# Transformer layer with modulated attention mixer and routed mixture of experts

A Trainium2 kernel in raw Bass, and a series of changes to it. Each change is traced through the code, then its result is given.

The kernel runs an adaptive modulation, an attention and spatial-gating mixer, and a top-4 mixture of 32 experts over 256 tokens, one instruction stream per engine, ordered across engines only by semaphores. In the expert phase each task gathers up to 64 tokens, and each turn multiplies eight gate and up units of task X while the four down chunks of task X - 1 are worked off. The sync engine streams weights through eight raw slots, twelve loads a turn; the scalar engine makes a rounded part in hi and the vector engine the remainder in lo. Gate and up sums use PSUM banks 0 and 1, down sums banks 2 to 5, and banks 6 and 7 are shared by gather, turn_gate_up, scatter and turn_weights. Counts such as unit_used, lo_ready, hsel_lo, down_used and landed say when a slot, part or bank may be reused.

## The inputs

The reference program's inputs, by name, type and shape:

~~~text
x: float32 [1, 256, 2048]
c: float32 [1, 2048]
w_ada: float32 [1, 2048, 12288]
b_ada: float32 [1, 12288]
w_in: float32 [1, 2048, 9224]
b_f: float32 [1, 8]
sgu_ln_g: float32 [1, 8, 128]
spatial_w: float32 [1, 8, 128, 128]
spatial_b: float32 [1, 8, 128]
w_proj_a: float32 [1, 1024, 2048]
w_proj_b: float32 [1, 1024, 2048]
w_o: float32 [1, 2048, 2048]
ln1_g: float32 [1, 2048]
ln1_b: float32 [1, 2048]
router_w: float32 [1, 2048, 32]
router_b: float32 [1, 32]
w_gate: float32 [1, 32, 2048, 512]
b_gate: float32 [1, 32, 512]
w_up: float32 [1, 32, 2048, 512]
b_up: float32 [1, 32, 512]
w_down: float32 [1, 32, 512, 2048]
b_down: float32 [1, 32, 2048]
ln2_g: float32 [1, 2048]
ln2_b: float32 [1, 2048]
~~~

## The kernel

This version passes the check below. Parts that the changes do not touch are left out, as marked.

~~~python
from contextlib import ExitStack
import concourse.bass as bass
from concourse import mybir
F32 = mybir.dt.float32
F32R = mybir.dt.float32r
I32 = mybir.dt.int32
U32 = mybir.dt.uint32
ALU = mybir.AluOpType
ACT = mybir.ActivationFunctionType
AX = mybir.AxisListType
P = 128
D = 2048
SEQ = 256
TB = SEQ // P
KD = D // P
AW = 1024
HEADS = 8
E = 32
TOPK = 4
FE = 512
FC = FE // P
ALPHA = 2.0 ** 0.25
EPS = 1e-5
LIMIT = 7.0
SWI = 1.702
NEG = -1e30
SCALE = P ** -0.5
COLS = 512
SLOTS = 64
OVER = SEQ // SLOTS - 1
EXTRA = 16
TASKS = E + EXTRA
GA = 10
GG = 8
F_COL = GA * COLS
RAW_SLOTS = 6
EXP_SLOTS = 8
HI_SLOTS = 4
LO_SLOTS = 4
GU = 8
TURN = GU + FC
KPU = 4
PAIRS = E // 2
KB = 1024
U_, V_, Q_, K_, VB_ = 0, AW, 2 * AW, 3 * AW, 4 * AW
NADA1 = 2 * KD
NPROJ = D // COLS
def layer(nc, A, mod_dram, out):
    ctx = ExitStack()
    with ctx:
        def sem(name):
            return ctx.enter_context(nc.semaphore(name))
        room = 207 * KB + 512
        ctx.enter_context(nc.sbuf_tensor("arena", [P, room // 4], F32))
        base = nc.sbuf_base - room
        cursor = [0]
        def place(name, shape, dt=F32, at=None):
            size = 4
            for n in shape[1:]:
                size *= n
            size = (size + 31) // 32 * 32
            if at is None:
                at = cursor[0]
                cursor[0] += size
            assert at + size <= room, (name, at + size, room)
            return nc.alloc_sbuf_tensor_at(name, shape, dt, offset=base + at)
        raw = [place(f"raw{s}", [P, KPU, COLS]) for s in range(RAW_SLOTS)]
        x = place("x", [P, TB, D])
        ident = place("ident", [P, P])
        ones = place("ones", [P, P])
        tri_incl = place("tri_incl", [P, P])
        tri_excl = place("tri_excl", [P, P])
        twin = place("twin", [P, SLOTS])
        slot_i = place("slot_i", [P, SLOTS], I32)
        slot_id = place("slot_id", [P, SLOTS])
        expert_i = place("expert_i", [P, E], I32)
        expert_id = place("expert_id", [P, E])
        bgu = place("bgu", [P, E, 2 * FC])
        pos1 = place("pos1", [P, TB, TASKS])
        comb = place("comb", [P, TB, TASKS])
        st = place("st", [P, 16, 6])
        mv = place("mv", [P, 16, 2])
        rstd = place("rstd", [P, 16])
        expert96_i = place("expert96_i", [OVER * E, 1], I32)
        expert96 = place("expert96", [OVER * E, 1])
        least96 = place("least96", [OVER * E, 1])
        task_i = place("task_i", [1, TASKS], I32)
        turns_i = place("turns_i", [1, 1], I32)
        turns_f = place("turns_f", [1, 1])
        rb_row = place("rb_row", [1, E])
        phase = cursor[0]
        hT = place("hT", [P, KD, SEQ])
        zA = place("zA", [P, TB, F_COL])
        zG = place("zG", [P, TB, GG * COLS])
        acc = place("acc", [P, 4, D])
        tmp = place("tmp", [P, 2, 1536])
        condT = place("condT", [P, KD])
        bada2 = place("bada2", [64, P])
        modrow = place("modrow", [64, P])
        modcol = place("modcol", [P, 64])
        mod1 = place("mod1", [P, 2 * KD])
        badaT = place("badaT", [P, 2 * KD])
        bsT = place("bsT", [P, HEADS])
        wf = place("wf", [P, KD, HEADS])
        bf_row = place("bf_row", [1, HEADS])
        lf = place("lf", [P, TB * HEADS])
        lt = place("lt", [P, TB * HEADS])
        cum = place("cum", [P, TB * HEADS])
        mx = place("mx", [P, 2, 8])
        sums = place("sums", [P, 8])
        cT = place("cT", [P, 2, KD])
        o_hT = phase
        o_zA = o_hT + 16 * KB
        o_zG = o_zA + 40 * KB
        o_acc = o_zG + 32 * KB
        o_tmp = o_acc + 32 * KB
        o_end = o_tmp + 12 * KB
        acc1 = place("acc1", [P, 2, D], at=o_zG)
        mask3 = place("mask3", [P, 3, P])
        cumT = place("cumT", [HEADS, SEQ])
        probs = tmp[:, 1, :].rearrange("p (h c) -> p h c", h=4)
        probsT = tmp[:, 0, :].rearrange("p (h c) -> p h c", h=4)
        wsT = tmp[:, 0, 0:HEADS * P].rearrange("p (g t) -> p g t", g=HEADS)
# ... lines 124 to 162 left out
        gate_up_T = gu_sb[:, 0, :]
        act = place("act", [P, FC * SLOTS], at=o_hT + 132 * KB)
        sel = place("sel", [P, TB, SLOTS], at=o_hT + 133 * KB)
        selw = place("selw", [P, TB, P], at=o_hT + 133 * KB + 512)
        selwT = place("selwT", [P, SEQ], at=o_hT + 134 * KB + 512)
        g2_row, ln2g, ln2b = [place(f"row_{n}", [P, D], at=o_hT + (32 + 8 * i) * KB) for i, n in enumerate(["g2", "ln2g", "ln2b"])]
        bank = ctx.enter_context(nc.psum_tensor("bank", [P, 8, COLS], F32))
# ... lines 170 to 266 left out
        hsel_hi = sem("hsel_hi")
        hsel_lo = sem("hsel_lo")
        gu_copied = sem("gu_copied")
        tsum_done = sem("tsum_done")
# ... lines 271 to 286 left out
        NCONST = 10
        n_rows = 7
        def ada_unit(k, j):
            return A["w_ada"][0, bass.ts(k, P), j * D:(j + 1) * D]
        def win_unit(g, u, gates=False):
            col = g * COLS + (HEADS if gates else 0)
            return A["w_in"][0, u * COLS:(u + 1) * COLS, bass.ds(col, COLS)].rearrange("(k p) f -> p k f", p=P)
        def square_unit(w, n, u):
            return w[0, u * COLS:(u + 1) * COLS, n * COLS:(n + 1) * COLS].rearrange("(k p) f -> p k f", p=P)
        def gu_unit(e, i):
            w = A["w_gate"] if i % 2 == 0 else A["w_up"]
            r = (i // 2) * KPU * P
            return w[0, e, r:r + KPU * P, :].rearrange("(k p) f -> p k f", p=P)
        def down_unit(e, c):
            return A["w_down"][0, e, c * P:(c + 1) * P, :].rearrange("p (n f) -> p n f", n=KPU)
        def flat(slot):
            return slot[:, :, :].rearrange("p k f -> p (k f)")
        MAIN_FILLS = NADA1 // RAW_SLOTS
        ADA_FILLS = NADA1 // RAW_SLOTS + 1
        PLAN = {0: (0, 4), 1: (0, 5), 2: (-1, 0), 3: (0, 6), 4: (0, 7), 5: (-1, 1),
                6: (1, 0), 7: (1, 1), 8: (-1, 2), 9: (1, 2), 10: (1, 3), 11: (-1, 3)}
        LAST_PLAN = {0: (0, 4), 1: (0, 5), 2: (-1, 0), 3: (0, 6), 4: (0, 7), 5: (-1, 1), 6: (-1, 2), 7: (-1, 3)}
        TAIL_DOWN = [8, 9, 10, 11]
        LO_BEHIND = {0: 0, 2: 1, 3: 2, 5: 3, 6: 4, 8: 5, 9: 6, 11: 7}
        DOWN_BEHIND = {1: -3, 4: -2, 7: -1, 10: 0}
        def place_of(plan, unit):
            return [j for j, u in plan.items() if u == unit][0]
        EXP_FILLS = [ADA_FILLS + 2 * KD] * 2 + [MAIN_FILLS + GA + GG + 2 * NPROJ] * 4 + [0] * 2
        GM = GA + GG
        block = ctx.enter_context(nc.Block())
        @block.sync
        def _(sp):
            def ada1_load(i, m):
                sp.dma_start(flat(raw[m]), ada_unit(3 * i + m // 2, m % 2)).then_inc(landed[m], 16)
# ... lines 321 to 329 left out
            def mixer_loads(g, gates, ada):
                first = isinstance(g, int) and g == 0
                for u in range(4):
                    if first:
                        sp.wait_ge(ada1_done, NADA1 - RAW_SLOTS + u + 1)
                    else:
                        sp.wait_ge(main_used, 4 * g + u - 3)
                    sp.dma_start(raw[2 + u][:, :, :], win_unit(g, u, gates)).then_inc(landed[2 + u], 16)
                    if ada:
                        j = u
                        if first and j < 2:
                            sp.wait_ge(ada1_done, NADA1 - 1 + j)
                        else:
                            sp.wait_ge(ada2_done, 4 * g + j - 1)
                        sp.dma_start(flat(raw[j % 2]), ada_unit(g, 2 + j)).then_inc(landed[j % 2], 16)
# ... lines 345 to 349 left out
            for n in range(NPROJ):
                for u in range(4):
                    sp.wait_ge(main_used, 4 * (GM + n) + u - 3)
                    w = A["w_proj_a"] if u < 2 else A["w_proj_b"]
                    sp.dma_start(raw[2 + u][:, :, :], square_unit(w, n, u % 2)).then_inc(landed[2 + u], 16)
            for n in range(NPROJ):
# ... lines 356 to 358 left out
            def task_load(s, src):
                sp.dma_start(raw[s][:, :, :], src).then_inc(landed[s], 16)
# ... lines 361 to 372 left out
            def expert_of(X):
                return sp.value_load(task_i[0:1, bass.ds(X, 1)], min_val=0, max_val=E - 1)
            def await_slot(X, j):
                if j in DOWN_BEHIND:
                    sp.wait_ge(down_used, X * FC + (DOWN_BEHIND[j] + 1))
                else:
                    sp.wait_ge(lo_ready, X * GU + LO_BEHIND[j])
            def turn_loads(X, m, plan):
                experts = {k: expert_of(X + k) for k in sorted({k for k, _ in plan.values()})}
                for j, (k, i) in plan.items():
                    await_slot(X, j)
                    if (k == -1 and i == 0) or (k == 1 and i < 2):
                        sp.sem_inc(loads_begun, 1)
                    task_load((TURN * (m + 1) + j) % EXP_SLOTS, down_unit(experts[k], i) if k == -1 else gu_unit(experts[k], i))
            sp.wait_ge(tables_done, 1)
            turns = sp.value_load(turns_i[0:1, 0:1], min_val=PAIRS - 1, max_val=PAIRS - 1 + EXTRA // 2)
# ... lines 389 to 394 left out
            for c, j in enumerate(TAIL_DOWN):
                await_slot(last, j)
                if c == 0:
                    sp.sem_inc(loads_begun, 1)
                task_load((TURN + j) % EXP_SLOTS, down_unit(e, c))
            sp.wait_ge(unit_used, last * GU + GU)
            for name, dst, src in [("g2", g2_row, mod_dram[3 * KD:4 * KD, :].rearrange("k c -> (k c)")),
# ... lines 402 to 408 left out
        def _(pool):
            steps = [0]
            def chain(ins):
                steps[0] += 1
                ins.then_inc(pool_step, 1)
                pool.wait_ge(pool_step, steps[0])
            def keep(t, op, base, partition, pattern, fill=0.0):
                return pool.affine_select(out=t, in_=t, compare_op=op, fill=fill, base=base, pattern=pattern,
                                          channel_multiplier=partition)
            pool.memset(acc1[:, :, :], 0.0).then_inc(acc1_zeroed, 1)
            chain(pool.memset(ident[:, :], 0.0))
            keep(ident[:, :], ALU.not_equal, 0, 1, [[-1, P]], 1.0).then_inc(consts_made, 1)
            pool.memset(ones[:, :], 1.0).then_inc(consts_made, 1)
            chain(pool.memset(tri_incl[:, :], 1.0))
            keep(tri_incl[:, :], ALU.is_ge, 0, -1, [[1, P]]).then_inc(consts_made, 1)
# ... lines 424 to 463 left out
        def _(pe):
            def T(dst, src, rows=P):
                return pe.transpose(dst, src, ident[0:rows, 0:rows])
# ... lines 467 to 489 left out
            for j in range(2):
                for k in range(KD):
                    last = pe.matmul(bank[:, 0, j * KD + k:j * KD + k + 1], acc1[:, j, k * P:(k + 1) * P], ones[:, 0:1],
                                     start=True, stop=True)
            last.then_inc(ada1_cols, 1)
            def main_unit(G, u):
                pe.wait_ge(landed[2 + u], (G + MAIN_FILLS + 1) * 16)
# ... lines 497 to 507 left out
            def win_group(G, parity):
                if not (isinstance(G, int) and G < 2):
                    pe.wait_ge(z_copied, G * 2 - 2)
                group(G, hT, [2 * parity, 2 * parity + 1])
# ... lines 512 to 518 left out
            for tb in range(TB):
                for k in range(KD):
                    pe.matmul(bank[:, 4, tb * HEADS:(tb + 1) * HEADS], hT[:, k, tb * P:(tb + 1) * P], wf[:, k, :],
                              start=(k == 0), stop=False)
                last = pe.matmul(bank[:, 4, tb * HEADS:(tb + 1) * HEADS], ones[0:1, :], bf_row[:, :], start=False, stop=True)
            last.then_inc(f_done, 1)
            def qkT(half):
# ... lines 526 to 536 left out
            def sgu():
                pe.wait_ge(vn_done, 2 * TB)
                pe.wait_ge(ws_masked, HEADS)
                pe.wait_ge(qkT_copied, 2 * HEADS)
                for g in range(HEADS):
                    pe.matmul(bank[:, 4 + g // 2, (g % 2) * SEQ:(g % 2 + 1) * SEQ], wsT[:, g, :],
                              zA[:, 0:TB, V_ + g * P:V_ + (g + 1) * P], start=True, stop=True).then_inc(sgu_done, 1)
            def cumulate():
# ... lines 545 to 547 left out
                pe.matmul(bank[:, 4, 0:HEADS], tri_incl[:, :], l0, start=True, stop=True)
                pe.matmul(bank[:, 4, HEADS:2 * HEADS], ones[:, :], l0, start=True, stop=False)
                pe.matmul(bank[:, 4, HEADS:2 * HEADS], tri_incl[:, :], l1, start=False, stop=True)
                pe.matmul(bank[0:HEADS, 5, 0:P], l0, tri_incl[:, :], start=True, stop=True)
                pe.matmul(bank[0:HEADS, 5, P:SEQ], l0, ones[:, :], start=True, stop=False)
                pe.matmul(bank[0:HEADS, 5, P:SEQ], l1, tri_incl[:, :], start=False, stop=True).then_inc(cum_done, 1)
            def scores(half):
# ... lines 555 to 566 left out
            def probsT_of(half):
                for hh in range(4):
                    pe.wait_ge(probs_done, 4 * half + hh + 1)
                    for b in range(3):
                        last = T(bank[:, 4 + hh, b * P:(b + 1) * P], probs[:, hh, b * P:(b + 1) * P])
                    last.then_inc(pT_done, 1)
# ... lines 573 to 580 left out
            def yaT():
                pe.wait_ge(z_copied, 2 * GM)
                for b in range(4):
                    for i in range(4):
                        tb, c = i // 2, 2 * b + i % 2
                        last = T(bank[:, b, i * P:(i + 1) * P], zA[:, tb, U_ + c * P:U_ + (c + 1) * P])
                    last.then_inc(yaT_done, 1)
# ... lines 588 to 596 left out
            for j in range(4):
                for k in range(KD):
                    last = pe.matmul(bank[:, 7, j * KD + k:j * KD + k + 1], acc[:, j, k * P:(k + 1) * P], ones[:, 0:1],
                                     start=True, stop=True)
            last.then_inc(cols2_done, 1)
            def project(n):
# ... lines 603 to 609 left out
                for u in range(4):
                    main_unit(GM + n, u)
                    off = V_ if u < 2 else Q_
                    for tb in range(TB):
                        for kk in range(KPU):
# ... lines 615 to 651 left out
            for tb in range(TB):
                for k in range(KD):
                    pe.matmul(bank[:, 0, tb * E:(tb + 1) * E], h2T[:, k, tb * P:(tb + 1) * P], rw[:, k, :],
                              start=(k == 0), stop=False)
                last = pe.matmul(bank[:, 0, tb * E:(tb + 1) * E], ones[0:1, :], rb_row[:, :], start=False, stop=True)
            last.then_inc(logit_done, 1)
            pe.wait_ge(mask_done, 2)
            pe.matmul(bank[:, 1, 0:E], tri_excl[:, :], mask[:, 0, :], start=True, stop=True)
            pe.matmul(bank[:, 1, E:2 * E], ones[:, :], mask[:, 0, :], start=True, stop=False)
            pe.matmul(bank[:, 1, E:2 * E], tri_excl[:, :], mask[:, 1, :], start=False, stop=True).then_inc(pos_done, 1)
            pe.wait_ge(over_masked, 1)
            for tb in range(TB):
                last = pe.matmul(bank[0:N96, 3, 0:1], mask96[:, tb, :], ones[:, 0:1], start=(tb == 0), stop=(tb == TB - 1))
            last.then_inc(over_counted, 1)
            pe.wait_ge(comb_done, 2)
# ... lines 667 to 669 left out
            def gather(X):
                pe.wait_ge(sel_ready, X + 1)
                for c in range(KD):
                    for tb in range(TB):
                        last = pe.matmul(bank[:, 6 + c // 8, (c % 8) * SLOTS:(c % 8 + 1) * SLOTS], h2[:, tb, c * P:(c + 1) * P],
                                         sel[:, tb, :], start=(tb == 0), stop=(tb == 1))
                    if c % 8 == 7:
                        last.then_inc(gathered, 1)
            gather(0)
            pe.wait_ge(over_flagged, 1)
            pe.matmul(bank[0:N96, 3, 32:33], tri_incl[0:N96, 0:N96], flag96[:, :], start=True, stop=True)
            pe.matmul(bank[0:1, 3, 64:65], flag96[:, :], ones[0:N96, 0:1], start=True, stop=True).then_inc(over_ranked, 1)
            pe.wait_ge(over_tabled, 2)
            for i in range(2 * TB):
# ... lines 684 to 691 left out
            last.then_inc(over_spread, 1)
            def gate_and_up(X, i):
                if i == 0:
                    pe.wait_ge(hsel_lo, X * 2 + 1)
                if i == GU // 2:
                    pe.wait_ge(hsel_lo, X * 2 + 2)
                pe.wait_ge(lo_ready, X * GU + (i + 1))
                for kk in range(KPU):
                    for part in (hi[i % HI_SLOTS], lo[i % LO_SLOTS]):
                        last = pe.matmul(bank[:, i % 2, :], hsel[:, (i // 2) * KPU + kk, :], part[:, kk, :],
                                         start=(i < 2 and kk == 0 and part is hi[i % HI_SLOTS]),
                                         stop=(i >= GU - 2 and kk == KPU - 1 and part is lo[i % LO_SLOTS]))
                last.then_inc(unit_used, 1)
            def turn_gate_up(X):
                pe.wait_ge(gu_copied, X * 2 + 2)
                for c in range(2 * FC):
                    last = pe.matmul(bank[:, 6, c * SLOTS:(c + 1) * SLOTS], gu_sb[:, c // FC, (c % FC) * P:(c % FC + 1) * P],
                                     twin[:, :], start=True, stop=True)
                last.then_inc(tsum_done, 1)
            def scatter(q, pieces):
                for i in pieces:
                    tb, n = i // 4, i % 4
                    if i >= 2:
                        pe.wait_ge(scatter_added, q * 8 + (i - 1))
                    pe.matmul(bank[:, 7 if i % 2 == 0 else 6, :], selwT[:, tb * P:(tb + 1) * P],
                              y[:, n * COLS:(n + 1) * COLS], start=True, stop=True).then_inc(scattered, 1)
            def turn_weights(q):
                pe.wait_ge(selw_ready, q + 1)
                for tb in range(TB):
                    last = T(bank[:, 7, tb * P:(tb + 1) * P], selw[:, tb, :])
                last.then_inc(selwT_done, 1)
            def down(X, q, off, c):
                if c == 0:
                    pe.wait_ge(act_ready, X)
                    pe.wait_ge(y_filled, X * 4)
                s = off % EXP_SLOTS
                pe.wait_ge(landed[s], (q * 3 + (off // EXP_SLOTS + EXP_FILLS[s] + 1)) * 16)
                for n in range(4):
                    last = pe.matmul(bank[0:SLOTS, 2 + n, :], act[:, c * SLOTS:(c + 1) * SLOTS],
                                     raw[s][:, n, :], start=(c == 0), stop=(c == FC - 1))
                last.then_inc(down_used, 1)
            def turn(X, q, m, plan, last=False):
                offs = [TURN * (m + 1) + place_of(plan, (-1, c)) for c in range(FC)]
                gate_and_up(X, 0)
                turn_gate_up(X - 1)
                gate_and_up(X, 1)
                gate_and_up(X, 2)
                pe.wait_ge(hsel_lo, X * 2 + 2)
                if m == 0:
                    pe.wait_ge(y_filled, X * 4)
                    pe.wait_ge(selwT_filled, q + 1)
                    scatter(q, [0])
                    pe.wait_ge(biased, X)
                    scatter(q, [1])
                else:
                    turn_weights(q)
                gate_and_up(X, 3)
                if m == 0:
                    scatter(q, [2, 3])
                down(X, q, offs[0], 0)
                gate_and_up(X, 4)
                if m == 0:
                    scatter(q, [4, 5])
                down(X, q, offs[1], 1)
                if m == 0:
                    scatter(q, [6, 7])
                gate_and_up(X, 5)
                gate_and_up(X, 6)
                if not last:
                    if m == 0:
                        pe.wait_ge(scatter_added, q * 8 + 8)
                    else:
                        pe.wait_ge(selwT_filled, q + 2)
                    gather(X + 1)
                down(X, q, offs[2], 2)
                gate_and_up(X, 7)
                down(X, q, offs[3], 3)
            pe.sem_inc(down_used, FC)
            pe.wait_ge(tables_done, 1)
            pe.wait_ge(combT_copied, 1)
            pe.wait_ge(row_in["bdown"], 16)
            for i in range(GU):
                tb, n = i // 4, i % 4
                gate_and_up(0, i)
                if i >= 2:
                    pe.wait_ge(bias_copied, i - 1)
                pe.matmul(bank[:, 4 + i % 2, :], combT[:, tb * P:(tb + 1) * P],
                          bdown[:, n * COLS:(n + 1) * COLS], start=True, stop=True).then_inc(bias_done, 1)
                if i == GU - 2:
                    gather(1)
            pe.wait_ge(bias_copied, GU)
            turns = pe.value_load(turns_i[0:1, 0:1], min_val=PAIRS - 1, max_val=PAIRS - 1 + EXTRA // 2)
            with pe.Fori(0, turns) as q:
                for m in range(2):
                    turn(q * 2 + (m + 1), q, m, PLAN)
            last_task = turns * 2 + 1
            turn(last_task, turns, 0, LAST_PLAN, last=True)
            pe.wait_ge(scatter_added, turns * 8 + 8)
            turn_gate_up(last_task)
            turn_weights(turns)
            for c in range(FC):
                down(last_task + 1, turns, TURN + TAIL_DOWN[c], c)
            pe.wait_ge(y_filled, last_task * 4 + 8)
            pe.wait_ge(selwT_filled, turns + 2)
            pe.wait_ge(biased, last_task + 1)
            scatter(turns + 1, range(8))
        @block.scalar
        def _(act_):
            def copy(dst, src, **k):
                return act_.activation(dst, src, ACT.Copy, **k)
# ... lines 802 to 814 left out
            copy(cT[:, 0, :], bank[:, 0, 0:KD]).then_inc(sig_c, 1)
            act_.activation(cT[:, 1, :], bank[:, 0, 0:KD], ACT.Sigmoid).then_inc(sig_c, 1)
            act_.wait_ge(rowsT_done, 1)
            copy(wsT[:, 0:4, :], bank[:, 2, :]).then_inc(rowsT_copied, 1)
# ... lines 819 to 826 left out
            def z_out(G, parity, dst, func):
                act_.wait_ge(main_used, G * 4 + 4)
                for tb in range(TB):
                    act_.activation(dst(tb), bank[:, 2 * parity + tb, :], func).then_inc(z_copied, 1)
            def zA_cols(G):
                return lambda tb: zA[:, tb, bass.ds(G * COLS, COLS)]
            with act_.Fori(0, 2) as i:
                for parity in range(2):
                    G = i * 2 + parity
# ... lines 836 to 840 left out
            with act_.Fori(3, 5) as i:
                for parity in range(2):
                    G = i * 2 + parity
# ... lines 844 to 850 left out
            def gate_out(G):
                z_out(G, G % 2, lambda tb: zG[:, tb, (G - GA) * COLS:(G - GA + 1) * COLS], ACT.Sigmoid)
            def qkT_out(half):
                for h in range(4 * half, 4 * half + 4):
                    act_.wait_ge(qkT_done, h + 1)
                    copy(zA[:, 0:TB, Q_ + h * P:Q_ + (h + 1) * P], bank[:, 4 + h % 4, 0:SEQ].rearrange("p (t c) -> p t c", t=TB),
                         scale=SCALE).then_inc(qkT_copied, 1)
                    copy(zA[:, 0:TB, K_ + h * P:K_ + (h + 1) * P], bank[:, 4 + h % 4, SEQ:2 * SEQ].rearrange("p (t c) -> p t c", t=TB)
                         ).then_inc(qkT_copied, 1)
            def cum_out():
                act_.wait_ge(cum_done, 1)
                copy(cum[:, :], bank[:, 4, 0:2 * HEADS]).then_inc(cum_copied, 1)
                copy(cumT[:, :], bank[0:HEADS, 5, 0:SEQ], scale=-1.0).then_inc(cum_copied, 1)
            def exps(half):
                act_.wait_ge(max_done, half + 1)
                for hh in range(4):
                    act_.activation(probs[:, hh, 0:P], probs[:, hh, 0:P], ACT.Exp, bias=mx[:, 1, 2 * hh:2 * hh + 1],
                                    accum_out=sums[:, 2 * hh:2 * hh + 1]).then_inc(exp_done, 1)
                    act_.activation(probs[:, hh, P:3 * P], probs[:, hh, P:3 * P], ACT.Exp, bias=mx[:, 1, 2 * hh + 1:2 * hh + 2],
                                    accum_out=sums[:, 2 * hh + 1:2 * hh + 2]).then_inc(exp_done, 1)
            def pT_out(half):
                for hh in range(4):
                    act_.wait_ge(pT_done, 4 * half + hh + 1)
                    copy(probsT[:, hh, :], bank[:, 4 + hh, 0:3 * P]).then_inc(pT_copied, 1)
            def oT_out(half):
                for h in range(4 * half, 4 * half + 4):
                    act_.wait_ge(oT_done, h + 1)
                    copy(zA[:, 0:TB, Q_ + h * P:Q_ + (h + 1) * P],
                         bank[:, 4 + h % 4, 0:SEQ].rearrange("p (t c) -> p t c", t=TB)).then_inc(oT_copied, 1)
            def yaT_out():
                for b in range(4):
                    act_.wait_ge(yaT_done, b + 1)
                    copy(zA[:, 0:TB, V_ + 2 * b * P:V_ + 2 * (b + 1) * P],
                         bank[:, b, :].rearrange("p (t c) -> p t c", t=TB)).then_inc(yaT_copied, 1)
# ... lines 885 to 914 left out
            def hi_part(X, i, off, q=0):
                s = off % EXP_SLOTS
                act_.wait_ge(landed[s], (q * 3 + (off // EXP_SLOTS + EXP_FILLS[s] + 1)) * 16)
                if not (isinstance(X, int) and X == 0 and i < HI_SLOTS):
                    act_.wait_ge(unit_used, X * GU + (i + 1 - HI_SLOTS))
                copy(hi[i % HI_SLOTS][:, :, :], raw[s][:, :, :]).then_inc(hi_ready, 1)
# ... lines 921 to 925 left out
                                accum_out=tops[:, 2 + tb:3 + tb]).then_inc(topw_done, 1)
            act_.wait_ge(combT_done, 1)
            copy(combT[:, :], bank[0:E, 2, 0:SEQ]).then_inc(combT_copied, 1)
            def tokens_hi(X):
                for b in range(2):
                    act_.wait_ge(gathered, X * 2 + (b + 1))
                    copy(hsel[:, 8 * b:8 * b + 8, 0:SLOTS], bank[:, 6 + b, :].rearrange("p (c s) -> p c s", s=SLOTS)
                         ).then_inc(hsel_hi, 1)
            def rows_of(X, i):
                act_.wait_ge(unit_used, X * GU + (GU - 1 + i))
                copy(gu_sb[:, i, :], bank[:, i, :]).then_inc(gu_copied, 1)
            def sigmoid(X):
                act_.wait_ge(gate_ready, X + 1)
                act_.activation(act[:, :], gate_up_T[:, 0:FC * SLOTS], ACT.Sigmoid, scale=SWI).then_inc(sig_ready, 1)
            def weights_out(q):
                act_.wait_ge(selwT_done, q + 1)
                copy(selwT[:, :], bank[:, 7, 0:SEQ]).then_inc(selwT_filled, 1)
            def rows_down(X, half):
                act_.wait_ge(down_used, X * FC + FC)
                for n in range(4):
                    copy(y[half * SLOTS:(half + 1) * SLOTS, n * COLS:(n + 1) * COLS],
                         bank[0:SLOTS, 2 + n, :]).then_inc(y_filled, 1)
            def turn(X, q, m, plan, last=False):
                def own(i):
                    hi_part(X, i, TURN * (m + 1) + place_of(plan, (0, i)), q)
                def ahead(i):
                    if not last:
                        hi_part(X + 1, i, TURN * (m + 1) + place_of(plan, (1, i)), q)
                own(4)
                sigmoid(X - 1)
                own(5)
                own(6)
                if m == 1:
                    weights_out(q)
                own(7)
                for i in range(3):
                    ahead(i)
                act_.wait_ge(act_ready, X)
                rows_of(X, 0)
                rows_of(X, 1)
                if not last:
                    tokens_hi(X + 1)
                ahead(3)
                rows_down(X, m)
            for i in range(1, HI_SLOTS):
                hi_part(0, i, i)
            tokens_hi(0)
            for i in range(HI_SLOTS, GU):
                hi_part(0, i, i)
            for i in range(3):
                hi_part(1, i, GU + i)
            rows_of(0, 0)
            rows_of(0, 1)
            tokens_hi(1)
            hi_part(1, 3, GU + 3)
            act_.wait_ge(tables_done, 1)
            turns = act_.value_load(turns_i[0:1, 0:1], min_val=PAIRS - 1, max_val=PAIRS - 1 + EXTRA // 2)
            with act_.Fori(0, turns) as q:
                for m in range(2):
                    turn(q * 2 + (m + 1), q, m, PLAN)
            last_task = turns * 2 + 1
            turn(last_task, turns, 0, LAST_PLAN, last=True)
            sigmoid(last_task)
            weights_out(turns)
            rows_down(last_task + 1, 1)
            for tb in range(TB):
                act_.wait_ge(var2, tb + 1)
                act_.activation(rstd[:, tb:tb + 1], mv[:, tb, 1:2], ACT.Sqrt).then_inc(std2, 1)
        @block.vector
        def _(dve):
            steps = [0]
            def chain(ins):
                steps[0] += 1
                ins.then_inc(dve_step, 1)
                dve.wait_ge(dve_step, steps[0])
            dve.wait_ge(sig_c, 2)
            chain(dve.tensor_tensor(condT[:, :], cT[:, 0, :], cT[:, 1, :], ALU.mult))
            dve.wait_ge(acc1_zeroed, 1)
            def add_unit(dst, slot, k, done):
                return dve.scalar_tensor_tensor(out=dst, in0=flat(slot), scalar=condT[:, k], in1=dst,
                                                op0=ALU.mult, op1=ALU.add).then_inc(done, 1)
            def ada1(i, m):
                n = i * RAW_SLOTS + m
                if not (isinstance(n, int) and n < 2):
                    dve.wait_ge(ada1_done, n - 1)
                dve.wait_ge(landed[m], (i + 1) * 16)
                add_unit(acc1[:, m % 2, :], raw[m], bass.ds(i * 3 + m // 2, 1), ada1_done)
            for m in range(RAW_SLOTS):
# ... lines 1014 to 1029 left out
            def ada2(k):
                for j in range(4):
                    if not (isinstance(k, int) and k == 0):
                        dve.wait_ge(ada2_done, k * 4 + j - 3)
                    dve.wait_ge(landed[j % 2], (k * 2 + j // 2 + ADA_FILLS + 1) * 16)
                    add_unit(acc[:, j, :], raw[j % 2], bass.ds(k, 1), ada2_done)
# ... lines 1036 to 1069 left out
            def gate_u():
                for g in range(HEADS):
                    dve.wait_ge(sgu_done, g + 1 if g % 2 else g + 2)
                    u = zA[:, 0:TB, U_ + g * P:U_ + (g + 1) * P]
                    dve.scalar_tensor_tensor(out=u, in0=bank[:, 4 + g // 2, (g % 2) * SEQ:(g % 2 + 1) * SEQ].rearrange("p (t c) -> p t c", t=TB),
                                             scalar=bsT[:, g:g + 1], in1=u, op0=ALU.add, op1=ALU.mult).then_inc(ya_done, 1)
# ... lines 1076 to 1091 left out
            def normalise(half):
                dve.wait_ge(exp_done, 8 * (half + 1))
                chain(dve.reciprocal(sums[:, :], sums[:, :]))
                for hh in range(4):
                    dve.tensor_scalar(probs[:, hh, 0:P], probs[:, hh, 0:P], sums[:, 2 * hh:2 * hh + 1], None, ALU.mult)
                    dve.tensor_scalar(probs[:, hh, P:3 * P], probs[:, hh, P:3 * P], sums[:, 2 * hh + 1:2 * hh + 2], None,
                                      ALU.mult).then_inc(probs_done, 1)
# ... lines 1099 to 1134 left out
            def norm_stats(t, tb, var):
                for i in range(4):
                    ins = dve.bn_stats(st[:, 4 * tb + i, :], t[:, tb, i * COLS:(i + 1) * COLS])
                chain(ins)
                chain(dve.bn_aggr(mv[:, tb, :], st[:, 4 * tb:4 * tb + 4, :].rearrange("p a b -> p (a b)")))
                dve.tensor_scalar(mv[:, tb, 1:2], mv[:, tb, 1:2], EPS, None, ALU.add).then_inc(var, 1)
            def norm_apply(t, tb, std, gain, bias):
                dve.wait_ge(std, tb + 1)
                row = t[:, tb, :]
                chain(dve.reciprocal(rstd[:, tb:tb + 1], rstd[:, tb:tb + 1]))
                chain(dve.tensor_scalar(row, row, mv[:, tb, 0:1], rstd[:, tb:tb + 1], ALU.subtract, ALU.mult))
                chain(dve.tensor_tensor(row, row, gain[:, :], ALU.mult))
                return dve.tensor_tensor(row, row, bias[:, :], ALU.add)
# ... lines 1148 to 1160 left out
            for tb in range(TB):
# ... lines 1162 to 1168 left out
                for i in range(TOPK):
                    hot = expert_id[:, :], topf[:, tb, i:i + 1]
                    if i == 0:
                        chain(dve.tensor_scalar(mask[:, tb, :], *hot, None, ALU.is_equal))
                        chain(dve.tensor_scalar(comb[:, tb, 0:E], *hot, topw[:, tb, 0:1], ALU.is_equal, ALU.mult))
                    else:
                        chain(dve.tensor_scalar(onehot[:, :], *hot, None, ALU.is_equal))
                        chain(dve.tensor_tensor(mask[:, tb, :], mask[:, tb, :], onehot[:, :], ALU.add))
# ... lines 1177 to 1180 left out
            def select(X):
                for tb in range(TB):
                    ins = dve.tensor_scalar(sel[:, tb, :], slot_id[:, :], pos1[:, tb, bass.ds(X, 1)], None, ALU.is_equal)
                ins.then_inc(sel_ready, 1)
            def thrice(t):
                return t.unsqueeze(1).to_broadcast([P, OVER, E])
# ... lines 1187 to 1217 left out
            def select_weighted(X, q):
                dve.wait_ge(selwT_filled, q + 1)
                for j in range(2):
                    for tb in range(TB):
                        ins = dve.tensor_scalar(selw[:, tb, j * SLOTS:(j + 1) * SLOTS], slot_id[:, :], pos1[:, tb, bass.ds(X + j, 1)],
                                                comb[:, tb, bass.ds(X + j, 1)], ALU.is_equal, ALU.mult)
                ins.then_inc(selw_ready, 1)
            def lo_part(X, i, off):
                dve.wait_ge(hi_ready, X * GU + (i + 1))
                dve.tensor_tensor(lo[i % LO_SLOTS][:, :, :], raw[off % EXP_SLOTS][:, :, :], hi[i % HI_SLOTS][:, :, :].bitcast(F32),
                                  ALU.subtract).then_inc(lo_ready, 1)
            def tokens_lo(X):
                for b in range(2):
                    dve.wait_ge(hsel_hi, X * 2 + (b + 1))
                    dve.tensor_tensor(hsel[:, 8 * b:8 * b + 8, SLOTS:P], bank[:, 6 + b, :].rearrange("p (c s) -> p c s", s=SLOTS),
                                      hsel[:, 8 * b:8 * b + 8, 0:SLOTS].bitcast(F32), ALU.subtract).then_inc(hsel_lo, 1)
            def add_back(q, pieces=range(8)):
                for i in pieces:
                    tb, n = i // 4, i % 4
                    dve.wait_ge(scattered, q * 8 + (i + 1))
                    o = out_acc[:, tb, n * COLS:(n + 1) * COLS]
                    dve.tensor_tensor(o, o, bank[:, 7 if i % 2 == 0 else 6, :], ALU.add).then_inc(scatter_added, 1)
            def activate(X, e):
                g, u = gate_up_T[:, 0:FC * SLOTS], gate_up_T[:, FC * SLOTS:2 * FC * SLOTS]
                bias = bgu[:, bass.ds(e, 1), :].rearrange("p a c -> p (a c)").unsqueeze(2).to_broadcast([P, 2 * FC, SLOTS])
                dve.wait_ge(tsum_done, X + 1)
                dve.tensor_tensor(gate_up_T.rearrange("p (c s) -> p c s", s=SLOTS),
                                  bank[:, 6, :].rearrange("p (c s) -> p c s", s=SLOTS), bias, ALU.add).then_inc(biased, 1)
                dve.wait_ge(biased, X + 1)
                dve.tensor_scalar(g, g, LIMIT, None, ALU.min).then_inc(gate_ready, 1)
                dve.tensor_scalar(u, u, LIMIT, -LIMIT, ALU.min, ALU.max).then_inc(up_ready, 1)
                dve.wait_ge(gate_ready, X + 1)
                dve.wait_ge(up_ready, X + 1)
                dve.scalar_tensor_tensor(out=u, in0=u, scalar=1.0, in1=g, op0=ALU.add, op1=ALU.mult).then_inc(gate_up, 1)
                dve.wait_ge(sig_ready, X + 1)
                dve.wait_ge(gate_up, X + 1)
                dve.tensor_tensor(act[:, :], u, act[:, :], ALU.mult).then_inc(act_ready, 1)
            def turn(X, q, m, plan, e, last=False):
                def own(i):
                    lo_part(X, i, TURN * (m + 1) + place_of(plan, (0, i)))
                own(4)
                activate(X - 1, e)
                own(5)
                if not last:
                    dve.wait_ge(gathered, X * 2 + 2)
                    select(X + 1)
                if m == 1:
                    select_weighted(X - 2, q)
                if m == 0:
                    add_back(q, [0, 1])
                own(6)
                if m == 0:
                    add_back(q, [2, 3])
                own(7)
                if m == 0:
                    add_back(q, range(4, 8))
                if not last:
                    for i in range(3):
                        lo_part(X + 1, i, TURN * (m + 1) + place_of(plan, (1, i)))
                    tokens_lo(X + 1)
                    lo_part(X + 1, 3, TURN * (m + 1) + place_of(plan, (1, 3)))
            dve.wait_ge(tables_done, 1)
            tokens_lo(0)
            for i in range(LO_SLOTS):
                lo_part(0, i, i)
            select(1)
            for i in range(GU):
                tb, n = i // 4, i % 4
                if i < LO_SLOTS:
                    lo_part(0, LO_SLOTS + i, LO_SLOTS + i)
                dve.wait_ge(bias_done, i + 1)
                dve.tensor_copy(out_acc[:, tb, n * COLS:(n + 1) * COLS], bank[:, 4 + i % 2, :]).then_inc(bias_copied, 1)
            for i in range(3):
                lo_part(1, i, GU + i)
            tokens_lo(1)
            lo_part(1, 3, GU + 3)
            turns = dve.value_load(turns_i[0:1, 0:1], min_val=PAIRS - 1, max_val=PAIRS - 1 + EXTRA // 2)
            with dve.Fori(0, turns) as q:
                for m in range(2):
                    X = q * 2 + (m + 1)
                    e = dve.value_load(task_i[0:1, bass.ds(X - 1, 1)], min_val=0, max_val=E - 1)
                    turn(X, q, m, PLAN, e)
            last_task = turns * 2 + 1
            e = dve.value_load(task_i[0:1, bass.ds(last_task - 1, 1)], min_val=0, max_val=E - 1)
            turn(last_task, turns, 0, LAST_PLAN, e, last=True)
            select_weighted(last_task - 1, turns)
            e = dve.value_load(task_i[0:1, bass.ds(last_task, 1)], min_val=0, max_val=E - 1)
            activate(last_task, e)
            add_back(turns + 1)
            dve.wait_ge(scatter_added, turns * 8 + 16)
            for name in ("g2", "ln2g", "ln2b"):
# ... lines 1309 to 1316 left out
_INS = ['x', 'c', 'w_ada', 'b_ada', 'w_in', 'b_f', 'sgu_ln_g', 'spatial_w', 'spatial_b', 'w_proj_a', 'w_proj_b', 'w_o',
        'ln1_g', 'ln1_b', 'router_w', 'router_b', 'w_gate', 'b_gate', 'w_up', 'b_up', 'w_down', 'b_down', 'ln2_g', 'ln2_b']
def kernel(**inputs):
# ... lines 1320 to 1324 left out
    for name in _INS:
        a = np.ascontiguousarray(inputs[name])
        arrays[f"in_{name}"] = a
        args[name] = nc.dram_tensor(f"in_{name}", a.shape, mybir.dt.from_np(a.dtype), kind="ExternalInput").ap()
    out = nc.dram_tensor("out_0", (1, SEQ, D), F32, kind="ExternalOutput").ap()
    mod_dram = nc.dram_tensor("mod_rows", (4 * KD, P), F32).ap()
# ... lines 1331 to 1334 left out
~~~

## The check

Each version is built for the chip and then run in the instruction-level simulator with its race detector on. The run must end, and the outputs must be finite and agree with the reference within bounds. A version can fail by a data race (a PSUM bank conflict among them), a semaphore race, a deadlock, NaN or inf, wrong values, a read of memory that it has not written, or a refusal by the build. The simulator fills memory that was never written with NaN and refuses most reads of bytes that still belong to an earlier tile.

## Change 1, to the kernel above

~~~diff
--- before.py
+++ after.py
@@ -88,6 +88,7 @@
         turns_i = place("turns_i", [1, 1], I32)
         turns_f = place("turns_f", [1, 1])
         rb_row = place("rb_row", [1, E])
+        warm = place("warm", [P, 1])
         phase = cursor[0]
         hT = place("hT", [P, KD, SEQ])
         zA = place("zA", [P, TB, F_COL])
@@ -734,36 +735,35 @@
                 offs = [TURN * (m + 1) + place_of(plan, (-1, c)) for c in range(FC)]
                 gate_and_up(X, 0)
                 turn_gate_up(X - 1)
-                gate_and_up(X, 1)
-                gate_and_up(X, 2)
-                pe.wait_ge(hsel_lo, X * 2 + 2)
+                for i in range(1, 4):
+                    gate_and_up(X, i)
                 if m == 0:
                     pe.wait_ge(y_filled, X * 4)
                     pe.wait_ge(selwT_filled, q + 1)
+                    pe.wait_ge(hsel_lo, X * 2 + 2)
                     scatter(q, [0])
                     pe.wait_ge(biased, X)
                     scatter(q, [1])
-                else:
-                    turn_weights(q)
-                gate_and_up(X, 3)
+                down(X, q, offs[0], 0)
                 if m == 0:
                     scatter(q, [2, 3])
-                down(X, q, offs[0], 0)
                 gate_and_up(X, 4)
+                down(X, q, offs[1], 1)
                 if m == 0:
                     scatter(q, [4, 5])
-                down(X, q, offs[1], 1)
+                gate_and_up(X, 5)
+                if m == 1:
+                    turn_weights(q)
+                gate_and_up(X, 6)
                 if m == 0:
                     scatter(q, [6, 7])
-                gate_and_up(X, 5)
-                gate_and_up(X, 6)
+                down(X, q, offs[2], 2)
                 if not last:
                     if m == 0:
                         pe.wait_ge(scatter_added, q * 8 + 8)
                     else:
                         pe.wait_ge(selwT_filled, q + 2)
                     gather(X + 1)
-                down(X, q, offs[2], 2)
                 gate_and_up(X, 7)
                 down(X, q, offs[3], 3)
             pe.sem_inc(down_used, FC)
@@ -955,11 +955,12 @@
                 sigmoid(X - 1)
                 own(5)
                 own(6)
+                own(7)
+                ahead(0)
                 if m == 1:
                     weights_out(q)
-                own(7)
-                for i in range(3):
-                    ahead(i)
+                ahead(1)
+                ahead(2)
                 act_.wait_ge(act_ready, X)
                 rows_of(X, 0)
                 rows_of(X, 1)
@@ -978,6 +979,7 @@
             rows_of(0, 1)
             tokens_hi(1)
             hi_part(1, 3, GU + 3)
+            act_.activation(warm[:, :], ones[:, 0:1], ACT.Sigmoid)
             act_.wait_ge(tables_done, 1)
             turns = act_.value_load(turns_i[0:1, 0:1], min_val=PAIRS - 1, max_val=PAIRS - 1 + EXTRA // 2)
             with act_.Fori(0, turns) as q:
@@ -1255,24 +1257,28 @@
             def turn(X, q, m, plan, e, last=False):
                 def own(i):
                     lo_part(X, i, TURN * (m + 1) + place_of(plan, (0, i)))
+                activate(X - 1, e)
                 own(4)
-                activate(X - 1, e)
                 own(5)
+                if m == 0:
+                    add_back(q, [0, 1])
                 if not last:
                     dve.wait_ge(gathered, X * 2 + 2)
                     select(X + 1)
                 if m == 1:
                     select_weighted(X - 2, q)
-                if m == 0:
-                    add_back(q, [0, 1])
                 own(6)
                 if m == 0:
                     add_back(q, [2, 3])
                 own(7)
                 if m == 0:
-                    add_back(q, range(4, 8))
+                    add_back(q, [4, 5])
                 if not last:
-                    for i in range(3):
+                    lo_part(X + 1, 0, TURN * (m + 1) + place_of(plan, (1, 0)))
+                if m == 0:
+                    add_back(q, [6, 7])
+                if not last:
+                    for i in range(1, 3):
                         lo_part(X + 1, i, TURN * (m + 1) + place_of(plan, (1, i)))
                     tokens_lo(X + 1)
                     lo_part(X + 1, 3, TURN * (m + 1) + place_of(plan, (1, 3)))
~~~

The change reorders the calls inside turn on the tensor, scalar and vector engines, moves a hsel_lo wait, and adds a small tile warm with one Sigmoid activation into it. Two things are to be checked: whether the three reordered turn functions can always advance without a cycle of waits, and whether scatter and turn_weights write bank 7 only after tokens_lo(X) has read it.

Units 0 to 3 await lo_ready up to X * 8 + 4, raised in the vector engine's previous turn or, for X = 1, before the loop, and turn_gate_up(X - 1) stands behind unit 0. So activate(X - 1) gets tsum_done, and its partner sigmoid(X - 1) stands behind own(4), which of this turn's units needs only unit 0. own(5) to own(7) and ahead(0) need units 1 to 4. With m == 0, units 4 to 6 need own(4) to own(6), and each scatter pair after the first needs the add_back pair before it, all issued earlier on the vector engine. The gather awaits the last add_back pair, behind lo_part(X + 1, 0), which needs ahead(0) and so unit 4. With m == 1, turn_weights(q) needs select_weighted, behind own(5). The loads for the chunks await at most lo_ready X * 8 + 7 and down_used X * 4 + 1. Every wait points to an earlier step, so no circle closes.

Bank 7 is read by tokens_lo(X), which raises hsel_lo to X * 2 + 2. That count is awaited directly before scatter(q, [0]). turn_weights(q) follows gate_and_up(X, 4), which awaits it at `if i == GU // 2:`. By the Trainium skill's page "TensorE: Matmul & The Clock Gate", matmuls start in program order, so both writes follow the read.

Verdict: it passes the check.

Result: the version passed the check.

## Change 2, on top of change 1

~~~diff
--- before.py
+++ after.py
@@ -740,7 +740,6 @@
                 if m == 0:
                     pe.wait_ge(y_filled, X * 4)
                     pe.wait_ge(selwT_filled, q + 1)
-                    pe.wait_ge(hsel_lo, X * 2 + 2)
                     scatter(q, [0])
                     pe.wait_ge(biased, X)
                     scatter(q, [1])
~~~

The change takes out the tensor engine's wait on hsel_lo that stands before scatter(q, [0]) in the turns with m == 0. Two things are to be checked: whether tokens_lo(X) has finished reading bank 7 before scatter(q, [0]) writes it, and whether gate_and_up reads the second half of hsel only after hsel_lo has reached X * 2 + 2.

scatter(q, [0]) follows gate_and_up(X, 3) on the tensor engine, and that unit waits `pe.wait_ge(lo_ready, X * GU + (i + 1))`, so X * 8 + 4. lo_ready rises by one per lo_part in unit order, and that count comes from lo_part(X, 3). In the vector engine's previous turn the line before it is `tokens_lo(X + 1)` for the same task; before the loop the pair is `tokens_lo(1)` and `lo_part(1, 3, GU + 3)`. The Trainium skill's page "PSUM — Partial Sum Buffer" calls the VectorE queue strict FIFO and lets an instruction's own increment fire on completion. Both subtractions of tokens_lo(X), the second of which reads bank 7, are thus over when unit 3 starts. They awaited hsel_hi, so the scalar copies from bank 7 are over too.

Units 0 to 3 read hsel chunks (i // 2) * 4 + kk, so 0 to 7, under the wait on X * 2 + 1. Units 4 to 7 read chunks 8 to 15. gate_and_up(X, 4) keeps its own `pe.wait_ge(hsel_lo, X * 2 + 2)`, which the diff leaves in place, so the second half is read only after it is complete.

Verdict: it passes the check.

Result: the version passed the check.

## Change 3, on top of change 1

~~~diff
--- before.py
+++ after.py
@@ -955,12 +955,11 @@
                 sigmoid(X - 1)
                 own(5)
                 own(6)
-                own(7)
-                ahead(0)
                 if m == 1:
                     weights_out(q)
-                ahead(1)
-                ahead(2)
+                own(7)
+                for i in range(3):
+                    ahead(i)
                 act_.wait_ge(act_ready, X)
                 rows_of(X, 0)
                 rows_of(X, 1)
~~~

The change moves weights_out(q) in the scalar engine's turn from behind ahead(0) to a place between own(6) and own(7). Two things are to be checked: whether turn_weights can raise selwT_done to the awaited count without any part that own(7) or ahead(0) makes, and whether weights_out has copied bank 7 before gather(X + 1) overwrites it.

turn_weights(q) stands behind gate_and_up(X, 5) in the turns with m == 1 and awaits selw_ready q + 1. Unit 5 awaits lo_ready X * 8 + 6, which own(5) on the scalar and vector engines supplies, and select_weighted(X - 2, q) follows own(5) on the vector engine. Chunks 0 and 1 before it await act_ready X, given by sigmoid(X - 1) and activate(X - 1), and the loads j = 2 and 5, whose awaits reach lo_ready X * 8 + 3 and down_used X * 4 - 1, both from the previous turn. own(7) and ahead(0) supply none of this. Once weights_out(q) is through, they need unit_used X * 8 + 4 and X * 8 + 5, which units 3 and 4 gave before turn_weights.

weights_out copies `bank[:, 7, 0:SEQ]`, the 256 columns that turn_weights wrote, and raises selwT_filled by one. That count rises once per pair; select_weighted passed at q + 1, and the tensor engine waits `pe.wait_ge(selwT_filled, q + 2)` before gather(X + 1). The copy completes before bank 7 is overwritten.

Verdict: it passes the check.

Result: the version passed the check.

## Change 4, on top of change 1

~~~diff
--- before.py
+++ after.py
@@ -979,7 +979,6 @@
             rows_of(0, 1)
             tokens_hi(1)
             hi_part(1, 3, GU + 3)
-            act_.activation(warm[:, :], ones[:, 0:1], ACT.Sigmoid)
             act_.wait_ge(tables_done, 1)
             turns = act_.value_load(turns_i[0:1, 0:1], min_val=PAIRS - 1, max_val=PAIRS - 1 + EXTRA // 2)
             with act_.Fori(0, turns) as q:
~~~

The change removes the scalar engine's Sigmoid activation from ones into warm that stands before the wait on tables_done. Two things are to be checked: whether no later instruction reads warm or waits on something that activation signalled, and whether sigmoid(X) computes the right values when its own activation is the first Sigmoid of the task phase.

The version it starts from brought in the name warm with two lines only: the placing, and this activation. The kernel above has no such tile, so its omitted lines cannot read it. The activation carries no then_inc, so hi_ready stands at 12 after hi_part(1, 3) with or without it, and no wait on any engine changes. The 32 bytes of warm keep their own place ahead of phase, and every later offset stays as it was.

The first Sigmoid of the task phase is now sigmoid(0) in turn 1. It waits `act_.wait_ge(gate_ready, X + 1)`, takes gate_up_T with scale=SWI, writes all 256 columns of act and raises sig_ready. Its inputs and output share nothing with warm. What the early call could supply is the loaded table set. The Trainium skill's page "ScalarE: Activation LUTs" says that a compiler pass puts a table load before every activation that needs one. A load then falls in front of the sigmoid inside the loop and costs about 2.7 µs each time it runs; the function evaluated is the same.

Verdict: it passes the check.

Result: the version passed the check.
